# A change to a kernel

A Trainium2 kernel in raw Bass. Each change is traced through the code before it is run; then its result is given, and at the end why.

## The inputs

From the reference program:

~~~python
D_MODEL = 1024
BATCH = 1
SEQ = 256
DEPTH = 2
N_MIXERS = 2
N_HGRN_LAYERS = (DEPTH + 1) // 2
N_DSA_LAYERS = DEPTH // 2
HGRN_EXPAND = 128
HGRN_HEADS = D_MODEL // HGRN_EXPAND
HGRN_DK = HGRN_EXPAND
HGRN_DV = D_MODEL // HGRN_HEADS
HGRN_CHUNK = 32
ATT_HEADS = 16
ATT_HEAD_DIM = D_MODEL // ATT_HEADS
ATT_KV_HEADS = 2
ATT_GROUP = ATT_HEADS // ATT_KV_HEADS
IDX_HEADS = 8
IDX_HEAD_DIM = 64
TOPK_MAX = 256
Q_BLOCK = 128
DSA_SPLITS = (ATT_HEADS * ATT_HEAD_DIM, ATT_KV_HEADS * ATT_HEAD_DIM, ATT_KV_HEADS * ATT_HEAD_DIM,
              IDX_HEADS * IDX_HEAD_DIM, IDX_HEAD_DIM, IDX_HEADS)
DSA_IN_WIDTH = sum(DSA_SPLITS)
REL_BUCKETS = 32
REL_MAX_DIST = 128
D_FF = 2816
CONV_WIDTH = 3
EPS = 1e-6
NEG_BIG = -1e30
TINY = 1e-30
N_EVEN = (DEPTH + 1) // 2
N_ODD = DEPTH // 2
N_NORMS = 6
D_FF_2 = ((8 * D_MODEL // 3 + 127) // 128) * 128
FFN_RES = 0.5
SB_HEADS = 8
SB_HEAD_DIM = 64
SB_WIDTH = SB_HEADS * SB_HEAD_DIM
SB_BLOCK = 128
CONV_CH = D_MODEL // 2
def setup_inputs(seed=0):
    out = dict(first_inputs(seed))
    for name, value in second_inputs(seed + 1).items():
        if name != "x":
            out[name + "_2"] = value
    return out
def setup_inputs(seed=0):
    import zlib
    import numpy as np
    out = dict(_drawn_inputs(seed))
    spreads = {}
    factors = {'gla_b_gate_2': 8.0}
    for name, (base, spread) in spreads.items():
        noise = np.random.default_rng([zlib.crc32(name.encode()), seed]).standard_normal(out[name].shape)
        drawn = base * np.exp(spread * noise) if base else spread * noise
        out[name] = __import__('jax').numpy.asarray(drawn.astype(out[name].dtype))
    for name, factor in factors.items():
        out[name] = (out[name] * factor).astype(out[name].dtype)
    return out
~~~

## The kernel

This version passes the check below. Parts that the changes do not touch are left out, as marked.

~~~python
from contextlib import ExitStack
import math
import numpy as np
import concourse.bass as bass
from concourse import mybir
F32 = mybir.dt.float32
F32R = mybir.dt.float32r
BF16 = mybir.dt.bfloat16
U8 = mybir.dt.uint8
ALU = mybir.AluOpType
ACT = mybir.ActivationFunctionType
AX_X = mybir.AxisListType.X
P = 128
D = 1024
SEQ = 256
NTB = SEQ // P
NK = D // P
FF = 2816
SLAB = 256
NF = FF // SLAB
RING = 4
# ... lines 22 to 31 left out
SB_HEADS = 8
CONV_TAPS = 31
# ... lines 34 to 36 left out
CONV_CHUNKS = 4
TAPS_AHEAD, TAPS_BETWEEN = 64, 8
BUCKETS = 32
MAX_DIST = 128
LEVELS = [1, 2, 4, 8, 16, 32, 64]
DISTS = 3 * P
BIAS_ROWS = 16
WARM_STEP, WARM_HEADS = 4, 3
# ... lines 45 to 50 stand in the diff
HGRN_OUT, DSA_OUT, HYB_OUT, GLA_OUT = (2, 3, 0, 1), (0, 1, 2, 3), (0, 1, 2, 3), (1, 2, 3, 0)
FFN_SLOTS = [(2, 3, 0, 1), (0, 1, 2, 3), (2, 3, 0, 1), (0, 1, 2, 3), (2, 3, 0, 1), (1, 2, 3, 0)]
AT_BANKS = [0, 1, 6]
IDENT, CAUSAL, STRICT, TRI, ONES, ONEHOT, ZEROS = 0, 128, 256, 384, 512, 640, 1024
CONST_COLS = ZEROS + 512
# ... lines 56 to 78 left out
class Tally:
    def __init__(self):
        self.n = {}
    def __call__(self, sem, more=1):
        self.n[sem] = self.n.get(sem, 0) + more
        return self.n[sem]
class Uses:
# ... lines 86 to 93 left out
    def skip(self, slot, n):
        self.uses[slot] += n
        self.dmas[slot] += 16 * n
def build(nc, A, out):
    with ExitStack() as ctx:
# ... lines 99 to 115 left out
        arena = sb("arena", [P, 16384])
        ps = ctx.enter_context(nc.psum_tensor("ps", [P, 8, 512], F32))
# ... lines 118 to 136 left out
        def words(a, n):
            return arena[:, a:a + n]
# ... lines 139 to 182 left out
        slab_used = [sem(f"slab_used{s}") for s in range(RING)]
# ... lines 184 to 194 left out
        proj_free = [sem(f"proj_free{s}") for s in range(RING)]
# ... lines 196 to 215 left out
        sb_z, sb_min, sb_ln, sb_sp, sb_rest, sb_w, sb_pv = (
            sem("sb_z"), sem("sb_min"), sem("sb_ln"), sem("sb_sp"), sem("sb_rest"), sem("sb_w"), sem("sb_pv"))
        cv_tap, cv_turn, cv_ms, cv_std, cv_norm, cv_back, cv_silu = (
            sem("cv_tap"), sem("cv_turn"), sem("cv_ms"), sem("cv_std"), sem("cv_norm"), sem("cv_back"), sem("cv_silu"))
        stored = sem("stored")
        block = ctx.enter_context(nc.Block())
        def col_slab(w, c0, n=SLAB):
            return w[:, bass.ds(c0, n)].rearrange("(c p) n -> p c n", p=P)
        def row_slab(w, r0):
            return w[bass.ds(r0, SLAB), :].rearrange("(c p) n -> p c n", p=P)
        def raw_cols(s, a=0, n=SLAB):
            return raw[s][:, :].rearrange("p (c n) -> p c n", c=NK)[:, :, a:a + n]
# ... lines 228 to 235 left out
        hyb_in, hyb_out = A["hyb_w_in_2"][0], A["hyb_w_out_2"][0]
# ... lines 237 to 260 left out
        def hyb_views():
            return dict(
                q=words(0, 1024).rearrange("p (c t) -> p c t", t=SEQ), k_all=words(1024, 1024),
                k=words(1024, 1024).rearrange("p (c t) -> p c t", t=SEQ),
                gate=words(3072, 1024).rearrange("p (s c t) -> p s c t", s=2, t=SEQ),
# ... lines 266 to 281 left out
        def _(sp):
            ring = Uses()
            def load(slot, pieces):
                u, _ = ring.take(slot, len(pieces))
                sp.wait_ge(slab_ready[slot], u + 1)
                for dst, src in pieces:
                    sp.dma_start(dst, src).then_inc(raw_full[slot], 16)
            def load_four_columns(w, c0, n):
                with sp.Fori(0, n) as i:
                    for s in range(RING):
                        sp.wait_ge(slab_ready[s], i + (ring.uses[s] + 1))
                        sp.dma_start(raw_cols(s), col_slab(w, i * (RING * SLAB) + (c0 + s * SLAB))).then_inc(raw_full[s], 16)
                for s in range(RING):
                    ring.skip(s, n)
# ... lines 296 to 298 left out
            def load_ffn(f):
# ... lines 300 to 306 left out
                with sp.Fori(0, NF - 2) as i:
                    sp.wait_ge(slab_ready[c], i + (ring.uses[c] + 1))
                    sp.dma_start(raw_cols(c), col_slab(up, i * SLAB + 2 * SLAB)).then_inc(raw_full[c], 16)
                    sp.wait_ge(slab_ready[d], i + (ring.uses[d] + 1))
                    sp.dma_start(raw_cols(d), col_slab(up, i * SLAB + (FF + 2 * SLAB))).then_inc(raw_full[d], 16)
                    sp.wait_ge(slab_ready[a], i + (ring.uses[a] + 1))
                    sp.dma_start(raw_rows(a), row_slab(down, i * SLAB + SLAB)).then_inc(raw_full[a], 16)
# ... lines 314 to 318 left out
            for s in range(RING):
                load(s, [(raw_cols(s), col_slab(hgrn_in, D + s * SLAB))])
# ... lines 321 to 325 left out
            load_four_columns(hgrn_in, 0, 1)
            load_four_columns(hgrn_in, 2 * D, 2)
# ... lines 328 to 330 left out
            load(0, [(raw_cols(0, 0, 64), ki), (raw_cols(0, 64, 64), ki), (raw_cols(0, P, P), col_slab(dsa_in, DSA_V, P))])
            load(1, [(raw_cols(1, 0, IDX_HEADS), col_slab(dsa_in, DSA_W, IDX_HEADS))])
            load(2, [(raw_cols(2), col_slab(dsa_in, DSA_QI))])
            load(3, [(raw_cols(3), col_slab(dsa_in, DSA_QI + SLAB))])
            for s in range(RING):
                load(s, [(raw_cols(s), col_slab(dsa_in, s * SLAB))])
            k0, k1 = (dsa_in[:, DSA_K + 64 * j:DSA_K + 64 * j + 64].rearrange("(c p) n -> p c n", p=P) for j in range(2))
            load(0, [(raw_cols(0, 64 * j, 64), k) for j, k in enumerate([k0, k0, k1, k1])])
# ... lines 339 to 348 stand in the diff
            for s in range(2):
                load(s, [(raw_cols(s), col_slab(gla_in, (4 + s) * SLAB))])
            load(2, [(raw_cols(2, 0, GATE_RANK), col_slab(gla_in, 12 * SLAB, GATE_RANK))])
            for j, col0 in enumerate(GLA_REST):
                load((3 + j) % RING, [(raw_cols((3 + j) % RING), col_slab(gla_in, col0 * SLAB))])
# ... lines 354 to 360 left out
        def _(pool):
# ... lines 362 to 366 left out
            def low_one(slot):
                u, _ = ring.take(slot)
                low(slot, u)
# ... lines 370 to 397 left out
            ring.skip(1, 1)
            low_one(2)
            low_one(3)
            low_four(1)
            low_one(0)
            pool.wait_ge(bias_in, 16 * (P // BIAS_ROWS))
            dsa = dsa_views()
            for tb in range(NTB):
                pool.wait_ge(at_mask, tb + 1)
                if tb == 0:
                    pool.memset(words(14336, 1024), 0.0).then_inc(keys_zeroed, 1)
# ... lines 409 to 412 left out
                    dst = bias_x[:, g:g + 4, :] if tb else dsa["bias_0"][:, g:g + 4, :]
                    pool.tensor_tensor(dst, bias_x[:, g:g + 4, SEQ - S:SEQ],
                                       dsa["mask"][:, tb, 0:S].unsqueeze(1).broadcast_to([P, 4, S]), ALU.add).then_inc(at_bias, 1)
            for s in (1, 2, 3, 0):
# ... lines 417 to 428 stand in the diff
            ring.skip(1, 1)
            for s in (2, 3, 0, 1, 2):
                low_one(s)
            ring.skip(3, 1)
            ring.skip(0, 1)
            for s in (1, 2, 3, 0):
                low_one(s)
            for s in GLA_OUT:
                low_one(s)
            low_ffn(5)
        @block.scalar
        def _(act):
            ring, want = Uses(), Tally()
            made = [0] * RING
            def link(ins):
                ins.then_inc(act_step, 1)
                act.wait_ge(act_step, want(act_step))
            def high(slot, u, full):
                act.wait_ge(raw_full[slot], full)
                act.wait_ge(slab_used[slot], u + 1)
                act.activation(w_hi[slot][:, :], raw[slot][:, :], ACT.Copy).then_inc(hi_done[slot], 1)
            def high_one(slot, dmas=1):
                high(slot, *ring.take(slot, dmas))
# ... lines 452 to 457 left out
            def all_copied():
                for s in range(RING):
                    act.wait_ge(proj_free[s], made[s] + 1)
            def evacuate(s, dst, scale=1.0, func=ACT.Copy, bank=None):
                act.wait_ge(slab_used[s], ring.uses[s] + 1)
                ins = act.activation(dst, ps[:, 4 + s if bank is None else bank, :], func, scale=scale).then_inc(proj_free[s], 1)
                made[s] += 1
                return ins
            def preload(func, at=154):
                act.activation(small[:, at:at + 1], eps_col, func)
            def square(tb, src, half=False):
# ... lines 469 to 472 left out
                act.activation(std[:, one], ssq[:, one], ACT.Sqrt, bias=eps_col4 if half else eps_col).then_inc(rms_std, 1)
# ... lines 474 to 479 left out
            def square_product(tb, last, half):
                if tb == 0:
                    act.wait_ge(half_done, want(half_done))
                else:
                    act.wait_ge(slab_used[last], ring.uses[last] + 1)
                square(tb, ps[:, 2 * tb:2 * tb + 2, :].rearrange("p b n -> p (b n)"), half)
            def split_block(tb, groups, gains):
                before = want(turned, NK // 2) - NK // 2
                for g, gain in zip(groups, gains):
                    act.wait_ge(turned, before + (g.stop + 1) // 2)
# ... lines 490 to 492 left out
            def ffn(conv, f_conv, f, once=lambda: None):
# ... lines 494 to 498 left out
                act.wait_ge(slab_used[b_], ring.uses[b_] + 1)
# ... lines 500 to 502 left out
                def up_done(b, i):
# ... lines 504 to 507 left out
                    else:
                        act.wait_ge(slab_used[d], i + (d0 + 1))
                def start_gate(b, i, odd):
# ... lines 511 to 513 left out
                    if conv:
                        for g in range(2):
                            c = i * 2 + (row_of["ffn_conv_w"] + f_conv * 132 + 88 + g * 22 + b)
                            cb = i * 2 + (row_of["ffn_conv_b"] + f_conv * 44 + g * 22 + b)
                            ins = act.activation(ff_c[:, b, g, :], bank[:, g * SEQ:g * SEQ + SEQ], ACT.Identity,
                                                 bias=cols[:, bass.ds(cb, 1)], scale=cols[:, bass.ds(c, 1)])
# ... lines 520 to 525 left out
                def split(b, i, last):
                    act.wait_ge(gt_done[b], i + (q0 + 2))
                    if b == 0 and not last:
                        act.wait_ge(slab_used[a], i + (a0 + 1))
# ... lines 530 to 558 left out
                ring.skip(a, NF - 1)
                ring.skip(c_, NF - 2)
                ring.skip(d, NF - 2)
                high_one(b_)
                if f < len(FFNS) - 1:
                    high_one(c_, NEXT_PIECES[f])
                alone(NF - 1, True)
# ... lines 566 to 571 stand in the diff
            act.wait_ge(eps_set, 2)
            preload(ACT.Sqrt)
            for tb in range(NTB):
                square_h(tb, 0)
            preload(ACT.Sigmoid)
# ... lines 577 to 580 left out
            high_one(0)
# ... lines 582 to 584 left out
            for s in range(1, RING):
                high_one(s)
            def linear_attention(H, values, gates, groups, gains):
                for s, j in values:
                    evacuate(s, la["v"][:, j, :])
                    high_one(s)
# ... lines 591 to 594 left out
                for tb in range(NTB):
# ... lines 596 to 599 left out
                    act.activation(head_std[:, tb * H:tb * H + H], head_ssq[:, tb * H:tb * H + H], ACT.Sqrt, scale=H / D,
                                   bias=eps_col).then_inc(la_std, 1)
# ... lines 602 to 604 left out
            for s in range(RING):
                high_one(s)
                act.wait_ge(slab_used[s], ring.uses[s])
                at = slice(s * 512, s * 512 + 512)
                act.activation(la["k"][:, at], ps[:, 4 + s, :], ACT.Sigmoid, scale=-1.0)
                act.activation(la["f"][:, at], ps[:, 4 + s, :], ACT.Sigmoid).then_inc(proj_free[s], 1)
            columns(n_first, n_rows, 2)
            act.wait_ge(lb_step, 1)
            act.activation(lb_b, lb_a, ACT.Exp).then_inc(lb_step, 1)
# ... lines 614 to 676 left out
            act.wait_ge(slab_used[0], ring.uses[0] + 1)
            for j in range(2):
                half = slice(64 * j, 64 * j + 64)
                ins = act.activation(dsa["k"][half, :, j, :], ps[half, 4, :].rearrange("p (g t) -> p g t", t=SEQ), ACT.Copy,
                                     scale=-64 ** -0.5)
            ins.then_inc(proj_free[0], 1)
            made[0] += 1
            UNITS = NTB * ATT_HEADS
            def exps(n):
# ... lines 686 to 688 left out
                act.activation(logit, logit, ACT.Exp, scale=-1.0,
                               bias=dsa["att_min"][:, n:n + 1], accum_out=dsa["att_sum"][:, n:n + 1]).then_inc(at_exp, 1)
# ... lines 691 to 709 left out
            high_one(FFN_SLOTS[2][2])
# ... lines 711 to 714 left out
            for l in range(2):
                last = FFN_SLOTS[2 + 2 * l][1]
                square_product(0, last, True)
                square_h(0, updates)
                square_product(1, last, True)
# ... lines 720 to 765 stand in the diff
                            .then_inc(x_hi_done, 1)
                    preload(ACT.Sqrt)
                    act.wait_ge(cv_ms, 1)
                    act.activation(ln_std, ln_mv.rearrange("p (b s) -> p b s", s=2)[:, :, 1], ACT.Sqrt, bias=eps_col)\
                        .then_inc(cv_std, 1)
                    preload(ACT.Silu, 155)
                    for c in range(4):
                        act.wait_ge(cv_back, c // 2 + 1)
                        act.activation(hyb["cs"][:, c, :], ps[:, 6 + c // 2, c % 2 * SEQ:c % 2 * SEQ + SEQ], ACT.Silu,
                                       bias=col("conv_ln_b_2", c), scale=col("conv_ln_g_2", c)).then_inc(cv_silu, 1)
                    for c in range(4):
                        act.wait_ge(cv_silu, c + 1)
                        act.activation(x_hi[:, 4 + c, :], hyb["cs"][:, c, :], ACT.Copy).then_inc(x_hi_done, 1)
                else:
                    la = gla_views()
                    act.dma_start(w_gate[0:GATE_RANK, :], A["gla_w_gate_2"][0]).then_inc(gate_in, 16)
                    for s in range(2):
                        evacuate(s, la["v"][:, s, :], bank=s)
# ... lines 784 to 795 left out
                    act.activation(la["e"], la["e"], ACT.Ln, bias=1.0).then_inc(gate_ln, 1)
                    high_one(3)
                    act.wait_ge(gate_log, 1)
                    act.activation(la["f"], la["x"], ACT.Exp, scale=1.0 / GLA_TAU).then_inc(gate_decay, 1)
# ... lines 800 to 813 left out
        def _(dve):
            used, made, want, lows = [0] * RING, [0] * RING, Tally(), Uses()
            def all_copied():
                for s in range(RING):
                    dve.wait_ge(proj_free[s], made[s] + 1)
            def link(ins):
                ins.then_inc(dve_step, 1)
                dve.wait_ge(dve_step, want(dve_step))
            def flat(bank, n=1):
                return ps[:, bank:bank + n, :].rearrange("p b n -> p (b n)")
            def copy_product(s, at, parts=(P, 512), scale=1.0, bank=None):
                used[s] += 1
                made[s] += 1
                dve.wait_ge(slab_used[s], used[s] + 1)
                dst, src = arena[0:parts[0], at:at + parts[1]], ps[0:parts[0], 4 + s if bank is None else bank, 0:parts[1]]
                dve.tensor_scalar(dst, src, scale, None, ALU.mult).then_inc(proj_free[s], 1)
# ... lines 830 to 832 left out
            def copy_four(n, at):
                with dve.Fori(0, n) as i:
                    for s in range(RING):
                        dve.wait_ge(slab_used[s], i + (used[s] + 2))
                        dve.tensor_copy(arena[:, bass.ds(i * 2048 + (at + s * 512), 512)], ps[:, 4 + s, :]).then_inc(proj_free[s], 1)
# ... lines 838 to 846 left out
            def split_block(tb, groups, gains):
                for g, gain in zip(groups, gains):
                    if g.start % 2 == 0:
                        dve.wait_ge(x_hi_done, want(x_hi_done, 2 // (g.stop - g.start)))
                    dve.scalar_tensor_tensor(block_chunks(x_lo, tb, g), turned_chunks(tb, g), gain,
                                             block_chunks(x_hi, tb, g).bitcast(F32), ALU.mult, ALU.subtract).then_inc(x_ready, 1)
            def split_normed(tb, name, i):
                split_block(tb, EACH, [col(name, i * NK + c) for c in range(NK)])
            def scaled_block(tb):
                r = inverse_rms(tb)
                for half in range(2):
                    at = slice(half * 512, half * 512 + 512)
                    dve.tensor_scalar(xn[:, tb, at], h[:, tb, at], r, None, ALU.mult).then_inc(xn_ready, 1)
            def product_done(tb, last):
                if tb == 0:
                    dve.wait_ge(half_done, want(half_done))
                else:
                    dve.wait_ge(slab_used[last], used[last] + 1)
# ... lines 865 to 867 left out
            def gain_block(tb, last):
                product_done(tb, last)
                dve.wait_ge(rms_sq, want(rms_sq, 0) + 1)
                for half in range(2):
                    at = slice(half * 512, half * 512 + 512)
                    dve.tensor_tensor(xn[:, tb, at], flat(2 * tb + half), gain_row[:, at], ALU.mult).then_inc(y_gained, 1)
            def add_normed_block(tb):
                r = inverse_rms(tb)
                dve.wait_ge(y_gained, want(y_gained, 2))
                dve.scalar_tensor_tensor(h[:, tb, :], xn[:, tb, :], r, h[:, tb, :], ALU.mult, ALU.add).then_inc(h_ready, 1)
            def final_block(tb):
                r = inverse_rms(tb)
                dve.scalar_tensor_tensor(h[:, tb, :], h[:, tb, :], r, gain_row, ALU.mult, ALU.mult).then_inc(h_ready, 1)
# ... lines 881 to 883 left out
            def low_one(slot):
                u, _ = lows.take(slot)
                dve.wait_ge(hi_done[slot], u + 1)
                dve.tensor_tensor(w_lo[slot][:, :], raw[slot][:, :], w_hi[slot][:, :].bitcast(F32), ALU.subtract)\
                    .then_inc(slab_ready[slot], 1)
# ... lines 889 to 927 left out
            def ffn(conv, f_conv, f):
# ... lines 929 to 933 left out
                def body(i, odd, last, alone=False):
# ... lines 935 to 955 left out
                    for b in range(2):
# ... lines 957 to 960 left out
                        dve.tensor_tensor(ff_g[:, b, :], ff_s[:, b, :], up, ALU.mult).then_inc(gt_done[b], 1)
# ... lines 962 to 973 left out
                lows.skip(c_, NF - 2)
                lows.skip(d, NF - 2)
                lows.skip(a, NF - 1)
                lows.skip(b_, 1)
                if f < len(FFNS) - 1:
                    low_one(c_)
# ... lines 980 to 985 stand in the diff
                used[d] += NF - 1
            def linear_attention(la, H, dv, groups, gains, value_lows):
                q, k, qt, f = la["q"], la["k"], la["qt"], la["f"]
                scores = la["scores"]
# ... lines 990 to 1009 left out
                def next_level(n, g):
# ... lines 1011 to 1028 left out
                    dve.tensor_tensor(k_lo, k_lo, by_up, ALU.mult).then_inc(la_factors, 1)
                    if n < len(LEVELS) - 1:
                        dve.tensor_tensor(decay(n + 1, g), lower, upper, ALU.mult).then_inc(la_decay, 1)
                for g in range(2):
                    dve.tensor_tensor(group(qt, g), group(q, g), group(f, g), ALU.mult).then_inc(la_factors, 1)
                for s in value_lows:
                    low_one(s)
                for n in range(H // 2):
                    dve.wait_ge(la_scores, want(la_scores))
                    dve.tensor_tensor(by_head(scores, n), by_head(flat(n), 0),
                                      ident.unsqueeze(1).broadcast_to([P, 4, P]), ALU.mult).then_inc(la_masked, 1)
# ... lines 1040 to 1048 left out
                gate = la["gate"].rearrange("p (s n) -> p s n", n=512)
# ... lines 1050 to 1075 left out
            for s in range(RING):
                dve.sem_inc(slab_ready[s], 1)
                dve.sem_inc(slab_used[s], 1)
                dve.sem_inc(proj_free[s], 1)
# ... lines 1080 to 1139 left out
            for tb in range(NTB):
                S = (tb + 1) * P
                score = dsa["score"][:, tb, 0:S]
                for hd in range(IDX_HEADS):
# ... lines 1144 to 1147 left out
                    if hd == 0:
                        dve.tensor_scalar(score, r, w, None, ALU.mult).then_inc(ix_acc, 1)
                    else:
                        dve.wait_ge(ix_acc, tb * IDX_HEADS + hd)
                        dve.scalar_tensor_tensor(score, r, w, score, ALU.mult, ALU.add).then_inc(ix_acc, 1)
# ... lines 1153 to 1168 left out
            def logits(n):
# ... lines 1170 to 1176 left out
                bias = bias_x[:, hd, :] if tb else dsa["bias_0"][:, hd, :]
# ... lines 1178 to 1186 left out
            def normalise(tb):
# ... lines 1188 to 1191 left out
                for half in range(2):
                    inv = dsa["att_inv"][:, a + 8 * half:a + 8 * half + 8].unsqueeze(2).broadcast_to([P, 8, 64])
                    dve.tensor_tensor(xn[:, tb, half * 512:half * 512 + 512].rearrange("p (h d) -> p h d", d=64),
                                      flat(4 + half).rearrange("p (h d) -> p h d", d=64), inv, ALU.mult).then_inc(xn_ready, 1)
# ... lines 1196 to 1218 left out
            split_normed(1, "norm_g_2", 0)
            for l in range(2):
                ffn(False, 0, 2 + 2 * l)
                after_ffn(2 + 2 * l, ("norm_g_2", l * 6 + 2), True)
                if l == 0:
# ... lines 1224 to 1250 stand in the diff
                                return
                            k, c = taps.pop(0)
                            src, dst, w = hyb["pad"][:, c, k:k + SEQ], hyb["co"][:, c, :], col("conv_dw_w_2", k * 4 + c)
                            if k == 0:
                                dve.tensor_scalar(dst, src, w, col("conv_dw_b_2", c), ALU.mult, ALU.add).then_inc(cv_tap, 1)
                            else:
                                dve.wait_ge(cv_tap, want(cv_tap))
                                dve.scalar_tensor_tensor(dst, src, w, dst, ALU.mult, ALU.add).then_inc(cv_tap, 1)
                    def stick_bound(hd):
                        dve.wait_ge(sb_z, hd + 1)
                        if hd >= 4:
                            dve.wait_ge(sb_sp, hd - 3)
                        dve.tensor_scalar(hyb["l"][:, hd % 4, :], ps[:, hd % 4, 0:3 * P], SOFTPLUS_EDGE, None, ALU.min)\
                            .then_inc(sb_min, 1)
                    def stick_softplus(hd):
                        dve.wait_ge(sb_ln, hd + 1)
                        if hd >= 4:
# ... lines 1268 to 1289 stand in the diff
                        ins = dve.bn_stats(ln_stats[:, 6 * tb:6 * tb + 6], ps[:, 6 + tb, :])
                    link(ins)
                    for tb in range(NTB):
                        ins = dve.bn_aggr(ln_mv[:, 2 * tb:2 * tb + 2], ln_stats[:, 6 * tb:6 * tb + 6])
                        if tb == NTB - 1:
                            ins.then_inc(cv_ms, 1)
                    dve.wait_ge(cv_std, 1)
                    link(dve.reciprocal(ln_rstd, ln_std))
                    for tb in range(NTB):
                        dve.tensor_scalar(xn[:, tb, 0:512], ps[:, 6 + tb, :], ln_mv[:, 2 * tb:2 * tb + 1], ln_rstd[:, tb:tb + 1],
                                          ALU.subtract, ALU.mult).then_inc(cv_norm, 1)
                    for c in range(4):
                        dve.wait_ge(x_hi_done, want(x_hi_done))
                        dve.tensor_tensor(x_lo[:, 4 + c, :], hyb["cs"][:, c, :], x_hi[:, 4 + c, :].bitcast(F32), ALU.subtract)\
                            .then_inc(x_ready, 1)
                else:
                    la = gla_views()
                    lows.skip(0, 1)
# ... lines 1308 to 1314 left out
                    dve.wait_ge(slab_used[2], used[2] + 1)
# ... lines 1316 to 1340 left out
        def _(pe):
            used, made, want = [0] * RING, [0] * RING, Tally()
# ... lines 1343 to 1351 left out
            def features(s, bank, a, n, at, fresh=None):
                for k in range(NK):
                    if fresh is not None:
                        pe.wait_ge(x_ready, fresh + max(k + 1, 2 * (bank - 4) + 2))
                    ins = three(ps[0:n, bank, at:at + SEQ], weights(s, k * SLAB + a, n), acts(k), k == 0, k == NK - 1)
                return ins
            def tokens(s, bank, a, n, at, blocks=range(NTB), fresh=None):
                for tb in blocks:
                    for k in range(NK):
                        if fresh is not None:
                            pe.wait_ge(x_ready, fresh + k + 1)
# ... lines 1363 to 1365 left out
            def feature_slab(s, fresh=None):
                features(s, 4 + s, 0, P, 0, fresh)
                return features(s, 4 + s, P, P, SEQ)
            def token_slab(s):
                return tokens(s, 4 + s, 0, SLAB, 0)
            def project_four(how, n, fresh=None):
                with pe.Fori(0, n) as i:
                    for s in range(RING):
                        pe.wait_ge(slab_ready[s], i + (used[s] + 2))
                        pe.wait_ge(proj_free[s], i + (made[s] + 1))
                        (how(s) if s or fresh is None else how(s, fresh)).then_inc(slab_used[s], 1)
                for s in range(RING):
                    used[s] += n
                    made[s] += n
            def begin(s):
                pe.wait_ge(slab_ready[s], used[s] + 2)
                pe.wait_ge(proj_free[s], made[s] + 1)
                used[s] += 1
                made[s] += 1
            def project(how, s):
                begin(s)
                how(s).then_inc(slab_used[s], 1)
            def half_token_slab(s, tb, fresh=None, bank=None):
                if tb == 0:
                    begin(s)
                ins = tokens(s, 4 + s if bank is None else bank, 0, SLAB, 0, [tb], fresh)
                if tb == NTB - 1:
                    ins.then_inc(slab_used[s], 1)
            def all_copied():
                for s in range(RING):
                    pe.wait_ge(proj_free[s], made[s] + 1)
            def x_new(n=NK):
                return want(x_ready, n) - n
            def x_split(n=NK):
                pe.wait_ge(x_ready, want(x_ready, n))
            def keep_warm(n, bank=7):
                z = zeros.bitcast(BF16)
                for _ in range(n):
                    pe.matmul(ps[:, bank, :], z[:, 0:P], z[:, 0:512], start=True, stop=True, skip_group_check=True)
            def turn_block(tb):
                for c in range(NK):
                    if c % 4 == 0:
                        pe.wait_ge(xn_ready, want(xn_ready))
                    at = tb * SEQ + c % 2 * P
                    ins = pe.transpose(ps[:, 4 + c // 2, at:at + P], xn[:, tb, c * P:c * P + P], ident)
                    if c % 2 == 1:
                        ins.then_inc(turned, 1)
            def project_out(slots, need, at={}, ks=range(NK)):
                for tb in range(NTB):
                    for k in ks:
# ... lines 1416 to 1426 left out
                        if tb == NTB - 1 and kk == 1:
                            ins.then_inc(slab_used[s], 1)
                for s in slots[ks.start // 2:ks.stop // 2]:
                    used[s] += 1
            def turn_after(tb, split):
                pe.wait_ge(x_ready, split)
                turn_block(tb)
# ... lines 1434 to 1438 left out
            def ffn(f, late=False, before_end=lambda: None):
                a, b_, c_, d = FFN_SLOTS[f]
                q0 = f * NF
                x0, x1 = x_new(), x_new()
# ... lines 1443 to 1521 left out
            def linear_attention(la, H, dv, rest, first):
# ... lines 1523 to 1532 left out
                for s in range(RING):
                    pe.wait_ge(proj_free[s], copied[s] + 1)
# ... lines 1535 to 1564 left out
                for s in range(H // 4):
                    pe.wait_ge(proj_free[CROSS_BANK[H] - 4 + s], made[CROSS_BANK[H] - 4 + s] + 1)
# ... lines 1567 to 1599 left out
            x0, x1 = x_new(), x_new()
# ... lines 1601 to 1606 left out
            tokens(1, 1, 0, IDX_HEADS, 0, [1]).then_inc(slab_used[1], 1)
            features(0, 0, 0, P, 0).then_inc(slab_used[0], 1)
# ... lines 1609 to 1627 left out
            for s in range(RING):
                pe.wait_ge(proj_free[s], copied[s] + 1)
# ... lines 1630 to 1672 left out
            keep_warm(8)
# ... lines 1674 to 1684 left out
            keep_warm(WARM_NORMED)
            turn_block(0)
            ffn(2, True)
            for l in range(2):
                keep_warm(WARM_NORMED)
# ... lines 1690 to 1700 stand in the diff
                        q, k = hyb["q"][a:a + 64, c, :], hyb["k"][a:a + 64, c, :]
                        bank = ps[:, hd % 4, :]
                        if hd >= 4:
                            pe.wait_ge(sb_w, hd - 3)
                        pe.matmul(bank[:, 0:SEQ], k[:, 0:P], q, start=True, stop=False, skip_group_check=True)
                        pe.matmul(bank[:, SEQ:SEQ + P], k[:, P:SEQ], q[:, P:SEQ], start=False, stop=False, skip_group_check=True)
                        for c0 in (0, SEQ):
                            ins = pe.matmul(bank[:, c0:c0 + P], ident, const[:, STRICT:STRICT + P], start=False, stop=False,
                                            skip_group_check=True)
                        ins.then_inc(sb_z, 1)
                    def stick_rest(hd):
                        pe.wait_ge(sb_sp, hd + 1)
                        bank, sp_ = ps[:, hd % 4, :], hyb["sp"][:, hd % 4, :]
                        tri, minus = const[:, TRI:TRI + P], const[:, ONES:ONES + P]
                        pe.matmul(bank[:, 0:SEQ], tri, sp_[:, 0:SEQ], start=False, stop=False, skip_group_check=True)
                        pe.matmul(bank[:, P:SEQ], minus, sp_[:, SEQ:3 * P], start=False, stop=False, skip_group_check=True)
                        pe.matmul(bank[:, SEQ:3 * P], tri, sp_[:, SEQ:3 * P], start=False, stop=True, skip_group_check=True)\
                            .then_inc(sb_rest, 1)
                    def stick_values(hd):
                        pe.wait_ge(sb_w, hd + 1)
                        a, c = hd % 2 * 64, hd // 2
                        w = hyb["w"][:, hd % 4, :]
                        o = ps[a:a + 64, 4 + c // 2, c % 2 * SEQ:c % 2 * SEQ + SEQ]
                        v0, v1 = v_of(hyb, 0, hd, 64), v_of(hyb, 1, hd, 64)
                        pe.matmul(o[:, 0:P], v0, w[:, 0:P], start=True, stop=True, skip_group_check=True)
                        pe.matmul(o[:, P:SEQ], v0, w[:, P:SEQ], start=True, stop=False, skip_group_check=True)
                        pe.matmul(o[:, P:SEQ], v1, w[:, SEQ:3 * P], start=False, stop=True, skip_group_check=True)\
                            .then_inc(sb_pv, 1)
                    def conv_turned():
                        pe.wait_ge(cv_tap, CONV_CHUNKS * CONV_TAPS)
                        for tb in range(NTB):
# ... lines 1732 to 1753 stand in the diff
                    keep_warm(WARM_NORMED, 4)
                    pe.wait_ge(cv_norm, NTB)
                    for c in range(4):
                        for tb in range(NTB):
                            at = c % 2 * SEQ + tb * P
# ... lines 1759 to 1762 left out
                    turn_after(0, base + 6)
                else:
                    la = gla_views()
                    x0, x1 = x_new(), x_new()
                    half_token_slab(0, 0, x0, 0)
                    half_token_slab(1, 0, None, 1)
                    turn_block(1)
                    half_token_slab(0, 1, x1, 0)
                    half_token_slab(1, 1, None, 1)
                    pe.wait_ge(slab_ready[2], used[2] + 2)
                    features(2, 2, 0, GATE_RANK, 0).then_inc(slab_used[2], 1)
# ... lines 1774 to 1796 left out
def kernel(**inputs):
# ... lines 1798 to 1804 left out
    A = {name: nc.dram_tensor("in_" + name, a.shape, mybir.dt.from_np(a.dtype), kind="ExternalInput").ap()
# ... lines 1806 to 1810 left out
~~~

## The check

Each version is built for the chip and then run in the instruction-level simulator with its race detector on. The run must end, and the outputs must be finite and agree with the reference within bounds. A version can fail by a data race, a semaphore race, a deadlock, NaN or inf, wrong values, a read of memory that it has not written, or a refusal by the build. The simulator fills memory that was never written with NaN and refuses most reads of bytes that still belong to an earlier tile.

## Change 1, to the kernel above

~~~diff
--- before.py
+++ after.py
@@ -45,6 +45,8 @@
 WARM_NORMED = 8
 EACH = [slice(c, c + 1, 1) for c in range(NK)]
 PAIRS = [slice(c, c + 2, 1) for c in range(0, NK, 2)]
+HYB_IN = ((0, 4), (1, 5), (2, 6), (3, 8), (2, 0), (3, 2), (0, 7), (1, 9), (2, 1), (3, 3))
+EARLY_NEXT = (False, False, True, False, False, False)
 GLA_REST = (0, 1, 2, 3, 6, 7, 8, 9, 10, 11)
 CROSS_BANK = {HG_HEADS: 4, GLA_HEADS: 5}
 NEXT_PIECES = (3, 1, 1, 1, 1)
@@ -339,10 +341,8 @@
             load_out(dsa_out, DSA_OUT, DSA_OUT)
             load_ffn(1)
             load_ffn(2)
-            load_four_columns(hyb_in, 6 * SLAB, 1)
-            load_four_columns(hyb_in, 0, 1)
-            for s in range(2):
-                load(s, [(raw_cols(s), col_slab(hyb_in, 4 * SLAB + s * SLAB))])
+            for s, col0 in HYB_IN:
+                load(s, [(raw_cols(s), col_slab(hyb_in, col0 * SLAB))])
             load_out(hyb_out, HYB_OUT, HYB_OUT)
             load_ffn(3)
             load_ffn(4)
@@ -417,12 +417,10 @@
                 low_one(s)
             low_ffn(1)
             low_ffn(2)
-            ring.skip(0, 1)
-            ring.skip(1, 1)
-            for s in (2, 3, 0, 1):
-                low_one(s)
-            for s in range(RING):
-                ring.skip(s, 2)
+            for s, n in ((0, 3), (1, 3), (2, 1), (3, 4)):
+                ring.skip(s, n)
+            low_one(2)
+            ring.skip(2, 2)
             low_ffn(3)
             low_ffn(4)
             ring.skip(0, 1)
@@ -566,6 +564,8 @@
                 preload(ACT.Sqrt)
                 if f < len(FFNS) - 1:
                     high_one(d)
+                if EARLY_NEXT[f]:
+                    high_one(a)
             act.dma_start(ident, A["shape_const"][:, IDENT:IDENT + P]).then_inc(first_in, 16)
             p0, t, k, src = row_src[0]
             act.dma_start(rows[p0:p0 + k, t, :], src).then_inc(first_in, 16)
@@ -720,46 +720,55 @@
                 split_normed(0, "norm_g_2", l * 6 + 2)
                 square_h(1, updates)
                 split_normed(1, "norm_g_2", l * 6 + 2)
-                high_one(2)
+                if l == 1:
+                    high_one(2)
                 high_one(3)
                 fetch_gain(A["norm_g_2"][l, 3])
                 if l == 0:
                     hyb = hyb_views()
+                    def sigmoid_gate(s, half):
+                        evacuate(s, hyb["gate"][:, half, :, :].rearrange("p c t -> p (c t)"), func=ACT.Sigmoid, bank=5)
+                    def softplus_logs(pair):
+                        for hd in (2 * pair, 2 * pair + 1):
+                            act.wait_ge(sb_min, hd + 1)
+                            logs = hyb["l"][:, hd % 4, :]
+                            link(act.activation(logs, logs, ACT.Exp))
+                        for hd in (2 * pair, 2 * pair + 1):
+                            logs = hyb["l"][:, hd % 4, :]
+                            act.activation(logs, logs, ACT.Ln, bias=1.0).then_inc(sb_ln, 1)
+                    def stick_weights(pair):
+                        for hd in (2 * pair, 2 * pair + 1):
+                            act.wait_ge(sb_rest, hd + 1)
+                            if hd >= 4:
+                                act.wait_ge(sb_pv, hd - 3)
+                            act.activation(hyb["w"][:, hd % 4, :], ps[:, hd % 4, 0:3 * P], ACT.Exp).then_inc(sb_w, 1)
+                    made[2] += 1
+                    high_one(2)
+                    sigmoid_gate(3, 0)
+                    high_one(3)
+                    for s in range(2):
+                        evacuate(s, hyb["v"][:, s, :], bank=s)
+                        high_one(s)
+                    evacuate(2, words(0, 512), bank=6)
+                    high_one(2)
+                    evacuate(3, words(1024, 512), 64 ** -0.5, bank=7)
+                    high_one(3)
+                    softplus_logs(0)
+                    softplus_logs(1)
                     made[0] += 1
-                    made[1] += 1
+                    sigmoid_gate(1, 1)
+                    stick_weights(0)
                     high_one(0)
                     high_one(1)
-                    for s in (2, 3):
-                        evacuate(s, hyb["gate"][:, s - 2, :, :].rearrange("p c t -> p (c t)"), func=ACT.Sigmoid)
-                        high_one(s)
-                    for s in range(RING):
-                        evacuate(s, words(s * 512, 512), 1.0 if s < 2 else 64 ** -0.5)
-                        if s < 2:
-                            high_one(s)
-                    for pair in range(SB_HEADS // 2 + 1):
-                        if pair < SB_HEADS // 2:
-                            for hd in (2 * pair, 2 * pair + 1):
-                                act.wait_ge(sb_min, hd + 1)
-                                logs = hyb["l"][:, hd % 4, :]
-                                link(act.activation(logs, logs, ACT.Exp))
-                            for hd in (2 * pair, 2 * pair + 1):
-                                logs = hyb["l"][:, hd % 4, :]
-                                act.activation(logs, logs, ACT.Ln, bias=1.0).then_inc(sb_ln, 1)
-                        if pair < 2:
-                            evacuate(pair, hyb["v"][:, pair, :])
-                        if pair == 0:
-                            high_one(0)
-                        if pair >= 1:
-                            for hd in (2 * pair - 2, 2 * pair - 1):
-                                act.wait_ge(sb_rest, hd + 1)
-                                if hd >= 4:
-                                    act.wait_ge(sb_pv, hd - 3)
-                                act.activation(hyb["w"][:, hd % 4, :], ps[:, hd % 4, 0:3 * P], ACT.Exp).then_inc(sb_w, 1)
-                        if pair == 1:
-                            high_one(1)
-                            high_one(2)
-                        if pair == 3:
-                            high_one(3)
+                    evacuate(2, words(512, 512), bank=6)
+                    stick_weights(1)
+                    high_one(2)
+                    evacuate(3, words(1536, 512), 64 ** -0.5, bank=7)
+                    softplus_logs(2)
+                    softplus_logs(3)
+                    stick_weights(2)
+                    high_one(3)
+                    stick_weights(3)
                     act.wait_ge(sb_pv, SB_HEADS)
                     for b in range(2):
                         act.activation(x_hi[:, 2 * b:2 * b + 2, :].rearrange("p c t -> p (c t)"), ps[:, 4 + b, :], ACT.Copy)\
@@ -980,6 +989,8 @@
                 body(NF - 1, 0, True, True)
                 if f < len(FFNS) - 1:
                     low_one(d)
+                if EARLY_NEXT[f]:
+                    low_one(a)
                 used[a] += NF
                 used[b_] += 2
                 used[c_] += NF - 1
@@ -1224,27 +1235,18 @@
                     hyb = hyb_views()
                     pad = CONV_TAPS - 1
                     dve.memset(hyb["pad"][:, :, 0:pad], 0.0)
-                    made[2] += 1
-                    made[3] += 1
-                    for s in range(RING):
-                        lows.skip(s, 1)
-                    for s in range(2):
-                        used[s] += 1
-                        made[s] += 1
-                        dve.wait_ge(slab_used[s], used[s] + 1)
-                        dve.wait_ge(proj_free[2 + s], made[2 + s] + 1)
-                        dve.tensor_tensor(hyb["pad"][:, 2 * s:2 * s + 2, pad:pad + SEQ],
-                                          ps[:, 4 + s, :].rearrange("p (c t) -> p c t", t=SEQ), hyb["gate"][:, s, :, :], ALU.mult)\
-                            .then_inc(proj_free[s], 1)
-                        if s == 0:
-                            low_one(2)
-                    for s in range(2):
-                        dve.wait_ge(proj_free[s], made[s] + 1)
-                    for s in (2, 3, 0, 1, 2, 3, 0, 1):
-                        used[s] += 1
-                    for s in (0, 1, 2, 3, 0, 1):
-                        made[s] += 1
-                    taps = [(k, c) for k in range(CONV_TAPS) for c in range(CONV_CHUNKS)]
+                    lows.skip(2, 1)
+                    def gated_half(half, u_slot, gate_slot):
+                        for s in (u_slot, gate_slot):
+                            used[s] += 1
+                            made[s] += 1
+                        dve.wait_ge(slab_used[u_slot], used[u_slot] + 1)
+                        dve.wait_ge(proj_free[gate_slot], made[gate_slot] + 1)
+                        dve.tensor_tensor(hyb["pad"][:, 2 * half:2 * half + 2, pad:pad + SEQ],
+                                          ps[:, 4, :].rearrange("p (c t) -> p c t", t=SEQ), hyb["gate"][:, half, :, :], ALU.mult)\
+                            .then_inc(proj_free[u_slot], 1)
+                        dve.wait_ge(proj_free[u_slot], made[u_slot] + 1)
+                    taps = [(k, 2 * half + c) for half in range(2) for k in range(CONV_TAPS) for c in range(2)]
                     def convolve(n):
                         for _ in range(n):
                             if not taps:
@@ -1268,22 +1270,52 @@
                             dve.wait_ge(sb_rest, hd - 3)
                         dve.tensor_tensor(hyb["sp"][:, hd % 4, :], ps[:, hd % 4, 0:3 * P], hyb["l"][:, hd % 4, :], ALU.max)\
                             .then_inc(sb_sp, 1)
-                    for n, s in ((4, 3), (8, 0), (10, 1)):
-                        convolve(n)
-                        low_one(s)
-                    convolve(18)
-                    for pair, (n_ln, out_slab, n_next) in enumerate([(13, None, 8), (10, 0, 5), (11, 1, 0), (6, 2, 6)]):
-                        for hd in (2 * pair, 2 * pair + 1):
-                            stick_bound(hd)
-                        convolve(n_ln)
-                        for hd in (2 * pair, 2 * pair + 1):
-                            stick_softplus(hd)
-                        if out_slab is not None:
-                            low_one(out_slab)
-                        convolve(n_next)
+                    def bounds(pair):
+                        stick_bound(2 * pair)
+                        stick_bound(2 * pair + 1)
+                    def softplus(pair):
+                        stick_softplus(2 * pair)
+                        stick_softplus(2 * pair + 1)
                     low_one(3)
+                    gated_half(0, 2, 3)
+                    convolve(3)
+                    low_one(3)
+                    convolve(2)
+                    low_one(0)
+                    low_one(1)
+                    convolve(9)
+                    low_one(2)
+                    convolve(7)
+                    bounds(0)
+                    low_one(3)
+                    convolve(6)
+                    softplus(0)
+                    convolve(5)
+                    bounds(1)
+                    convolve(12)
+                    softplus(1)
+                    for s in (0, 1):
+                        used[s] += 1
+                        made[s] += 1
+                    convolve(CONV_TAPS * 2 - (3 + 2 + 9 + 7 + 6 + 5 + 12))
+                    gated_half(1, 0, 1)
+                    low_one(0)
+                    low_one(1)
+                    convolve(16)
+                    low_one(2)
+                    bounds(2)
+                    convolve(6)
+                    bounds(3)
+                    softplus(2)
+                    convolve(6)
+                    softplus(3)
+                    low_one(3)
+                    convolve(8)
                     low_of_banks(2)
                     convolve(CONV_CHUNKS * CONV_TAPS)
+                    for s in (2, 3):
+                        used[s] += 2
+                        made[s] += 2
                     dve.wait_ge(cv_tap, CONV_CHUNKS * CONV_TAPS)
                     dve.wait_ge(cv_turn, 1)
                     for tb in range(NTB):
@@ -1690,11 +1722,20 @@
                 turn_block(0)
                 if l == 0:
                     hyb = hyb_views()
-                    keep_warm(WARM_NORMED, 0)
-                    x_new()
-                    turn_after(1, x_new(0))
-                    project_four(feature_slab, 1, x_new())
-                    project_four(feature_slab, 1)
+                    x0, x1 = x_new(), x_new()
+                    def slab_into(bank, s, fresh=None):
+                        begin(s)
+                        features(s, bank, 0, P, 0, fresh)
+                        features(s, bank, P, P, SEQ).then_inc(slab_used[s], 1)
+                    half_token_slab(0, 0, x0, 0)
+                    half_token_slab(1, 0, None, 1)
+                    turn_block(1)
+                    slab_into(4, 2, x1)
+                    slab_into(5, 3)
+                    half_token_slab(0, 1, None, 0)
+                    half_token_slab(1, 1, None, 1)
+                    slab_into(6, 2)
+                    slab_into(7, 3)
                     all_copied()
                     def stick_logits(hd):
                         a, c = hd % 2 * 64, hd // 2
@@ -1732,22 +1773,31 @@
                             for c in range(4):
                                 ins = pe.transpose(ps[:, 6 + tb, c * P:c * P + P], hyb["co"][:, c, tb * P:tb * P + P], ident)
                         ins.then_inc(cv_turn, 1)
-                    for step in range(SB_HEADS // 2 + 2):
-                        if step < SB_HEADS // 2:
-                            stick_logits(2 * step)
-                            stick_logits(2 * step + 1)
-                        if step < 2:
-                            project(token_slab, step)
-                        elif step < SB_HEADS // 2 + 1:
-                            keep_warm(WARM_STEP)
-                        if step == 2:
-                            all_copied()
-                        if 1 <= step < SB_HEADS // 2 + 1:
-                            stick_rest(2 * step - 2)
-                            stick_rest(2 * step - 1)
-                        if step >= 2:
-                            stick_values(2 * step - 4)
-                            stick_values(2 * step - 3)
+                    def heads(step, pair):
+                        step(2 * pair)
+                        step(2 * pair + 1)
+                    heads(stick_logits, 0)
+                    slab_into(4, 0)
+                    heads(stick_logits, 1)
+                    slab_into(5, 1)
+                    heads(stick_rest, 0)
+                    slab_into(6, 2)
+                    for s in range(2):
+                        pe.wait_ge(proj_free[s], made[s] + 1)
+                    heads(stick_values, 0)
+                    heads(stick_rest, 1)
+                    slab_into(7, 3)
+                    all_copied()
+                    heads(stick_logits, 2)
+                    heads(stick_values, 1)
+                    heads(stick_logits, 3)
+                    keep_warm(2 * WARM_STEP)
+                    heads(stick_rest, 2)
+                    keep_warm(WARM_STEP)
+                    heads(stick_values, 2)
+                    heads(stick_rest, 3)
+                    keep_warm(WARM_STEP)
+                    heads(stick_values, 3)
                     base = x_new(6)
                     project_out(HYB_OUT, lambda tb, k: base + k // 2 + 1, ks=range(4))
                     conv_turned()
~~~

### Trace

1. The diff, in order.
 - Constants: `HYB_IN` gives ten (slot, column) loads; `EARLY_NEXT` is true only for f=2.
 - SP: the hybrid input slabs are loaded in `HYB_IN` order.
 - Pool: skips of 3, 3, 1, 4 on slots 0..3, `low_one(2)`, then skip 2 more on slot 2.
 - ACT `ffn`: `high_one(a)` is added at the end for f=2.
 - ACT hybrid part: evacuations from banks 0, 1, 5, 6, 7; softplus and weights steps regrouped.
 - DVE `ffn`: `low_one(a)` for f=2.
 - DVE hybrid part: `gated_half`, a new order of `taps`, low parts and stick steps rearranged.
 - PE: v into banks 0 and 1, `slab_into` banks 4..7, stick steps in a new order, warm matmuls on bank 7.

2. Do loads and consumers agree per slot? With the out slab, the loads are: slot 0 v0, u1, out (3); slot 1 v1, gate1, out (3); slot 2 u0, q0, q1, out (4); slot 3 gate0, k0, k1, out (4). `FFN_SLOTS[2]` is (2,3,0,1), so ACT converts slots 0, 1, 2 at the end of ffn(2), then slot 3. Later it takes 2, 3, 0, 1, 2, 3, and 0, 1, 2, 3 for out. The totals are 3, 3, 4, 4.

3. Low parts: on slot 2, DVE makes u0 in `ffn`, skips q0, then makes q1 and out. Pool skips one, makes q0, skips two. Slot 3 is four times DVE. Slots 0 and 1 are DVE three times, and Pool skips three. Both ledgers end at 3, 3, 4, 4. The two engines' increments of `slab_ready[2]` are chained: ACT cannot convert q0 before u0 was used, nor q1 before q0 was used.

4. Columns 6,7 are u, 8,9 gate, 4,5 v, 0,1 q and 2,3 k, as in the removed loads. q goes to words 0 and 512, k to 1024 and 1536 with `64 ** -0.5`. The layout agrees with `q` and `k_all` in `hyb_views`.

5. Can PE write a bank that is still being read? Banks 0 and 1 held product block 0; x0 comes from the h that was built out of it. Before `turn_block(1)`, tokens wait up to x0+8, which replaces the removed `turn_after`. `slab_into(4, 2, x1)` waits for at least x1+2, and k=7 waits for x1+8, before banks 5..7 are touched. `all_copied()` covers v0, v1, u0/q0, gate0/k0 before logits enter banks 0..3 and u1/gate1 enter banks 4 and 5. q1 and k1 use `begin`, which waits for the evacuations of q0 and k0. `stick_values` writes bank 4 after the waits on `proj_free[0]` and `[1]`. Warm matmuls on bank 7 follow the second `all_copied`. These accesses are ordered.

6. Do the `proj_free` counts hold? Slot 2 gets DVE's u0, then ACT's q0 and q1. ACT adds 1+2 to `made[2]`, DVE adds 1+2, PE adds 3. Slot 3 gets 3 and slots 0 and 1 get 2 on all three engines. DVE's wait after u0 cannot be met by q0's increment, since PE's `begin(2)` for q0 waits for u0's own. No mixed increments remain unordered.

7. Is there a wait cycle? DVE's `bounds(0)` needs `sb_z` 2, which needs k0 evacuated; its low part was made earlier. ACT's `softplus_logs(1)` needs `sb_min` 4, which needs logits 2 and 3 after u1, whose low part is ready. `gated_half(1, 0, 1)` follows `softplus(1)`, and ACT's gate1 evacuation follows `softplus_logs(1)`. PE's rest 1 needs `sb_sp` 4, already given. `bounds(2)` needs k1 evacuated; ACT does that after `stick_weights(1)`, whose `sb_rest` 4 is reachable. `stick_weights(2)` needs `sb_rest` 6, after `softplus(2)`. The chain drains.

8. Next, the taps. Before, k was outermost over four channels: tap 5 (k=1, c=0) was the first to call `dve.wait_ge(cv_tap, want(cv_tap))`, with value 1. Tap i waited for i-4, exactly its producer. Now `taps = [(k, 2 * half + c) for half in range(2) for k in range(CONV_TAPS) for c in range(2)]`. Taps 1 and 2 have k=0 and skip `want`. Tap 3 waits for 1, tap 4 for 2, tap 31 for 29, tap 62 for 60. In half 0 each waits for i-2, its producer, so these are ordered.

9. What happens at the half boundary? 44 taps run, then 62-44=18, so half 0 ends at tap 62 with the tally at 60. `convolve(16)` issues 63..78. Taps 63 and 64 are k=0 for c=2 and c=3: `cv_tap` is incremented, but `want` is not called. Tap 65 (k=1, c=2) reads and rewrites `hyb["co"][:, 2, :]`, written by tap 63. Its wait is `want` = 61, and the value needed is 63. Tap 66 waits for 62 and needs 64. Every later tap waits for i-4 and needs i-2; tap 124 waits for 120 and needs 122.

10. Does anything else order tap 63 before tap 65? They are consecutive calls inside one `convolve(16)`; only tap 64 stands between, on another channel, and no `link` or other wait occurs. The wait for 61 can be met with tap 63 unfinished. The Trainium skill, on the VectorE page about DRAIN, states that a same-engine read after write is not made safe by the drain. It adds that one intervening DVE op hid staleness in its measurements, so the numbers may come out right; that is an observation about timing, and no semaphore orders the pair. The kernel itself links dependent DVE operations throughout.

11. Aliasing of `v`, `gate`, `l`, `sp`, `w` cannot be fully formed, as most of `hyb_views` is left out; the verdict does not rest on it.

12. Weighing: slots, banks and wait chains close. The tap tally falls two short for the whole second half, leaving read-modify-write of `hyb["co"]` unordered on DVE. This stands on every schedule, so the forecast is a data race report, first at tap 65. The residual doubt is whether the detector accepts one intervening operation.

Verdict before the run: it fails with a data race (chance of passing: 14 in 100).

### Result

The version failed with a data race.

~~~text
RaceCondition: Single-core race (core 0)
READ(arena) without proper synchronization with prior op WRITE(arena) which is DVE instruction #887, but this READ is only synchronized with DVE instructions through #884.
Prior Instruction I-4407 : DVE TensorScalarPtr out=[dt.float32@arena_set+6912:[[16384, 128], [1, 256]]] in=[dt.float32@arena_set+5692:[[16384, 128], [1, 256]], dt.float32@cols_set+491:[[640, 128], [1, 1]], dt.float32@cols_set+615:[[640, 128], [1, 1]]] op0=AluOpType.mult reverse0=False op1=AluOpType.add reverse1=False apply_transpose=False is_tensor_scalar_addr=False is_scalar_tensor_tensor=False is_tensor_tensor_scan=False negate_second_output=False  update:S[cv_tap]++1
Current Instruction I-4410 : DVE TensorScalarPtr wait:S[cv_tap]>=61 out=[dt.float32@arena_set+6912:[[16384, 128], [1, 256]]] in=[dt.float32@arena_set+5693:[[16384, 128], [1, 256]], dt.float32@cols_set+495:[[640, 128], [1, 1]], dt.float32@arena_set+6912:[[16384, 128], [1, 256]]] op0=AluOpType.mult reverse0=False op1=AluOpType.add reverse1=False apply_transpose=False is_tensor_scalar_addr=False is_scalar_tensor_tensor=True is_tensor_tensor_scan=False negate_second_output=False  update:S[cv_tap]++1
~~~

## Trying a fix

Steps 9 and 10 found this: I-4410 is tap 65, waiting for `S[cv_tap]>=61` and reading `arena_set+6912`, which tap 63 (I-4407, DVE instruction #887) writes. It needs 63. The reordered `taps` needs `want` advanced once for each k=0 tap of the second half.

~~~diff
--- before.py
+++ after.py
@@ -1255,4 +1255,6 @@
                             src, dst, w = hyb["pad"][:, c, k:k + SEQ], hyb["co"][:, c, :], col("conv_dw_w_2", k * 4 + c)
                             if k == 0:
+                                if c >= 2:
+                                    want(cv_tap)
                                 dve.tensor_scalar(dst, src, w, col("conv_dw_b_2", c), ALU.mult, ALU.add).then_inc(cv_tap, 1)
                             else:
~~~

Taps 63 and 64 now move the tally from 60 to 62, so tap 65 waits for 63 and tap 124 for 122, each the producer of its channel. The first half is unchanged, no wait exceeds the increments already issued, and the total of 124 stays, so no deadlock follows. The remaining risk is a fault that the early stop hid, such as an overlap in the left-out `hyb_views` or `low_of_banks`. Chance of passing: 80 in 100.

The patched version passed the check.

The pass confirms that the tally moved to 62 puts every second-half tap behind its channel's last tap, and that no hidden fault shows up in the check; the patched version was not run on a chip. The patch cures the fault. It gives up no part of the change and adds only the order that `hyb["co"]` needs. Its `c >= 2` is tied to the two-channel halves of `taps`.

## Why change 1 failed

The rule that decides is the detector's: a DVE read of bytes that an earlier DVE instruction wrote needs a wait that covers that write, or an explicit drain between the two. Before the change all four k=0 taps came first, so the one lag of four matched every channel. The Trainium skill's VectorE page agrees that the DRAIN is no fence, but measured that one intervening DVE op removes the staleness, so harm on a chip is unclear.

The trace in hindsight. The forecast was right, and steps 8 and 9 decided it. The failure settles the doubt of step 12: the detector does not accept an intervening operation as order. On step 11, the patched version passed the check, so no aliasing fault in the left-out parts of `hyb_views` showed there.

To carry over. When a loop's order changes and its wait value comes from a tally that some iterations skip, recompute the value against the producer's increment at the first dependent trip of each new group.
